# A change to a kernel

A Trainium2 kernel in raw Bass. Each change is traced through the code before it is run; then its result is given, and at the end why.

## The inputs

From the reference program:

~~~python
D_MODEL = 1024
BATCH = 1
SEQ = 512
DEPTH = 1
DEC_BATCH = 8
DEC_SEQ = 8
PAST_LEN = 1024
PAGE_SIZE = 128
HEAD_DIM = 64
ATT_WIDTH = D_MODEL // 2
RWKV_WIDTH = D_MODEL - ATT_WIDTH
N_Q_HEADS = ATT_WIDTH // HEAD_DIM
N_KV_HEADS = 2
Q_PER_KV = N_Q_HEADS // N_KV_HEADS
KV_WIDTH = N_KV_HEADS * HEAD_DIM
WINDOW = 128
ATT_BLOCK = WINDOW
ATT_SCALE = HEAD_DIM ** -0.5
N_RWKV_HEADS = RWKV_WIDTH // HEAD_DIM
D_DECAY_LORA = 64
D_AAA_LORA = 64
D_GATE_LORA = 128
D_MV_LORA = 32
RWKV_SIZES = (RWKV_WIDTH, D_DECAY_LORA, RWKV_WIDTH, RWKV_WIDTH, D_AAA_LORA, D_GATE_LORA)
N_ATT_COLS = ATT_WIDTH + 2 * KV_WIDTH
N_RWKV_COLS = sum(RWKV_SIZES)
N_IN_COLS = N_ATT_COLS + N_RWKV_COLS
DECAY_SCALE = math.exp(-0.5)
GN_EPS = 64e-5
LN_EPS = 1e-5
N_EXPERTS = 16
N_EXPERT_GROUPS = 4
EXPERTS_PER_GROUP = N_EXPERTS // N_EXPERT_GROUPS
TOP_K = 2
EXPERT_FF = D_MODEL // 2
ALPHA = (2 * DEPTH) ** 0.25
BETA = (8 * DEPTH) ** -0.25
F32 = jnp.float32
~~~

The reference program's inputs, by name, type and shape:

~~~text
x_prompt: float32 [1, 512, 1024]
x_sample: float32 [8, 8, 1024]
cache_k: float32 [1, 8, 128, 2, 64]
cache_v: float32 [1, 8, 128, 2, 64]
state_wkv: float32 [1, 8, 8, 64, 64]
state_shift: float32 [1, 8, 1024]
w_in: float32 [1, 1024, 2560]
w_vres_in: float32 [0, 1024, 32]
mu_rwkv: float32 [1, 1792]
mu_vres: float32 [0, 32]
sinks: float32 [1, 8]
decay_w0: float32 [1, 512]
decay_w2: float32 [1, 64, 512]
aaa_a0: float32 [1, 512]
aaa_a2: float32 [1, 64, 512]
vres_v0: float32 [0, 512]
vres_v2: float32 [0, 32, 512]
gate_g2: float32 [1, 128, 512]
k_k: float32 [1, 512]
k_a: float32 [1, 512]
r_k: float32 [1, 8, 64]
gn_g: float32 [1, 512]
gn_b: float32 [1, 512]
w_o: float32 [1, 1024, 1024]
ln1_g: float32 [1, 1024]
ln1_b: float32 [1, 1024]
w_router: float32 [1024, 16]
router_bias: float32 [16]
w_gate: float32 [1, 16, 1024, 512]
w_up: float32 [1, 16, 1024, 512]
w_down: float32 [1, 16, 512, 1024]
ln2_g: float32 [1, 1024]
ln2_b: float32 [1, 1024]
~~~

## The kernel

This version passes the check below. Parts that the changes do not touch are left out, as marked.

~~~python
from contextlib import ExitStack
import math
import numpy as np
import concourse.bass as bass
from concourse import mybir
ALU = mybir.AluOpType
ACT = mybir.ActivationFunctionType
AX = mybir.AxisListType.X
F32 = mybir.dt.float32
I32 = mybir.dt.int32
BF16 = mybir.dt.bfloat16
P = 128
D = 1024
KT = D // P
NP_ = 512
NS = 64
NB = 8
TS = NS // NB
NT = NP_ + NS
HD = 64
CHUNK = 64
CHUNKS = NP_ // CHUNK
# ... lines 23 to 26 left out
CAP = 128
OVER = 2 * NT // (CAP + 1)
# ... lines 29 to 40 left out
    0, 14, 28, 32, 36, 40, 44, 48, 52, 56, 64, 66, 82)
def constant_table():
    i = np.arange(P)
# ... lines 44 to 56 stand in the diff
    band = (diff >= 0) & (diff < WIN)
    t_["band"] = np.where(np.concatenate([band & (kj >= P), band], 1), 0.0, NEG)
    row = np.arange(P)
# ... lines 60 to 62 left out
    for b2 in range(2):
        dm[:, b2, :WIN] = np.where(w[None, :] > rt[:, None], 0.0, NEG)
        c = np.arange(NS)
        ok = (c[None, :] // TS == (b2 * 4 + rb)[:, None]) & (c[None, :] % TS <= rt[:, None])
        dm[:, b2, WIN:] = np.where(ok, 0.0, NEG)
    t_["bandd"] = dm.reshape(P, 384)
    t_["ident2"] = (s % HD == np.arange(HD)[None, :]).astype(float)
    t_["blk"] = (s // HD == t // HD).astype(float)
    t_["before"] = (s < t).astype(float)
    t_["ones"] = np.ones((P, P))
    t_["reset"] = np.ones((P, NT))
    t_["reset"][:, 0:NP_:CHUNK] = 0
    t_["reset"][:, NP_::TS] = 0
    t_["batch"] = (s % NS // TS == np.arange(NB)[None, :]).astype(float)
    t_["rank"] = np.tile(np.arange(float(P)), (P, 1))
    tok = np.arange(5)[None, :] * P + i[:, None]
    t_["tok_high"] = (tok // 32 * 32).astype(float)
    t_["tok_low"] = (tok % 32).astype(float)
    t_["iota4"] = np.tile(np.arange(4.0), (P, 1))
    t_["slot0"] = np.tile(np.arange(E) * float(CAP), (P, 1))
    t_["item"] = np.tile(np.arange(float(OVER)), (P, 1))
    t_["tri"] = np.tile((np.arange(E)[None, :] < np.arange(E)[:, None]).astype(float).reshape(1, -1), (P, 1))
# ... lines 85 to 99 left out
def hymba_step(nc, i_, o_):
    with ExitStack() as ctx:
        sems = {}
        def sem(name):
            if name not in sems:
                sems[name] = ctx.enter_context(nc.semaphore(name))
            return sems[name]
# ... lines 107 to 122 left out
        def C(name):
            o, w = CAT[name]
            return v2(o_const + o, w)
        ident = C("ident")
# ... lines 127 to 131 left out
        R4, K4, V4, A4, B4, SG4, G4 = (v3(o_rwkv + n * 4 * NT, 4, NT) for n in range(7))
        WA, GL = A4[:, 0, :], A4[:, 1, :]
# ... lines 134 to 143 left out
        kc = v3(u, NB, P); u += NB * P
        vc = v3(u, NB, P); u += NB * P
        kcT = v3(u, NB, P); u += NB * P
# ... lines 147 to 151 left out
        PM, PI, SQ = (v3(o_temp + 2 * n * NT, 2, NT) for n in range(3))
        mixtmp = v3(o_mixtmp, 2, 592)
        u = o_u
        TOK = [v3(u + n * 512, 4, P) for n in range(4)]; u += 2048
        BG = [v2(u + n * 1024, 1024) for n in range(2)]; u += 2048
        KG = [v2(u + n * 1024, 1024) for n in range(2)]; u += 2048
        o_x = u + 2 * 512
        NM, X, XT, W1, RHS, GH = ([v2(u + (2 * k + n) * 512, 512) for n in range(2)] for k in range(6))
        rwkv7 = v3(o_rwkv, 7, 4 * NT)
        Z0 = v4(o_temp, 4, NB, HD)
        stage = [v2(o_xt, 1024), v2(o_xt + 1024, 1024), v2(o_mixtmp, 1024), v2(o_temp + 2048, 1024)]
# ... lines 163 to 169 stand in the diff
        x1 = v3(o_rwkv + 24576, 5, D)
        xres = v3(o_rwkv + 24576 + 5 * D, 2, D)
        x1T = v3(o_mixtmp, KT, P)
# ... lines 173 to 214 left out
        x1d = nc.dram_tensor("x1_rows", [NT, D], F32).ap()
        ysd = nc.dram_tensor("expert_rows", [SLOTS, D], F32).ap()
        idxd = nc.dram_tensor("slot_token", [SLOTS, 1], I32).ap()
        def trows(i):
            return P if i < 4 else NS
# ... lines 220 to 222 left out
        ps = ctx.enter_context(nc.psum_tensor("ps", [P, 8, 512], F32))
# ... lines 224 to 227 left out
        def mix_dst(m):
            if m == 0:
                return WA
            if m == 1:
                return GL
# ... lines 233 to 246 stand in the diff
            return slice(64 * p, 64 * p + 64)
        class Tally:
            def __init__(self, eng):
                self.eng, self.n = eng, {}
            def up(self, ins, name):
                ins.then_inc(sem(name), 1)
                self.n[name] = self.n.get(name, 0) + 1
            def link(self, ins, name):
                self.up(ins, name)
                self.eng.wait_ge(sem(name), self.n[name])
# ... lines 257 to 264 left out
        def _(sp):
            sp.dma_start(ident, i_["consts"][:, 0:P]).then_inc(sem("ld_first"), 16)
# ... lines 267 to 292 left out
            sp.dma_start(o_["k_sample"].rearrange("l b w h d -> (l b w) (h d)"), Ks[0:NS, :]).then_inc(sem("kv_out"), 16)
            sp.dma_start(o_["v_sample"].rearrange("l b w h d -> (l b w) (h d)"), Vs[0:NS, :]).then_inc(sem("kv_out"), 16)
# ... lines 295 to 298 left out
            sp.dma_start(o_["shift_prompt"][0], i_["x_prompt"][0, NP_ - 1:NP_, :]).then_inc(sem("out"), 16)
            sp.dma_start(o_["shift_sample"][0], i_["x_sample"][:, TS - 1, :]).then_inc(sem("out"), 16)
# ... lines 301 to 312 left out
            sp.wait_ge(sem("so_ev"), NB + 1)
            sp.dma_start(o_["wkv_prompt"][0, 0].rearrange("h v k -> v h k"),
                         GH[1][0:HD, :].rearrange("v (h k) -> v h k", k=HD)).then_inc(sem("st_out"), 16)
            def load_residual(i):
                sp.dma_start(xres[0:P, i, :], i_["x_prompt"][0, i * P:(i + 1) * P, :]).then_inc(sem(f"ld_rows{i}"), 16)
            sp.wait_ge(sem("so_ps"), NB + 1)
# ... lines 319 to 322 left out
            sp.wait_ge(sem("st_out"), 16 * (NB + 1))
            sp.wait_ge(sem("gn_out"), 4)
            load_residual(1)
            def load_expert(e, s, ahead=True):
                for nm, W, src in (("gate", WG, i_["w_gate"]), ("up", WU, i_["w_up"]), ("down", WD, i_["w_down"])):
# ... lines 328 to 330 left out
                    sp.dma_start(W[s], w.rearrange("a (k p) n -> p (a k) n", p=P)).then_inc(sem(f"w{nm}{s}"), 16)
            load_expert(0, 0, False)
            for i in range(5):
# ... lines 334 to 338 left out
                if i + 2 < 5:
                    n = i + 2
                    src = i_["x_prompt"][0, n * P:(n + 1) * P, :] if n < 4 else i_["x_sample"].rearrange("b t d -> (b t) d")
                    sp.dma_start(xres[0:trows(n), n % 2, :], src).then_inc(sem(f"ld_rows{n % 2}"), 16)
# ... lines 343 to 349 left out
            sp.wait_ge(sem("slots"), 2)
            more = sp.value_load(flag_i[0:1, :], min_val=0, max_val=OVER)
            with sp.If(more > 0):
                sp.wait_ge(sem("down_ps"), E)
                sp.wait_ge(sem("up_ps"), E)
                def load_more(o):
                    e = sp.value_load(eid_i[0:1, bass.ds(o, 1)], min_val=0, max_val=E - 1)
                    for W, src in ((WG, i_["w_gate"]), (WU, i_["w_up"]), (WD, i_["w_down"])):
                        sp.dma_start(W[0], src[0, bass.ds(e, 1)].rearrange("a (k p) n -> p (a k) n", p=P)) \
# ... lines 359 to 373 left out
        def _(pool):
            zrow = v2(o_mixa, D)
            T = Tally(pool)
            T.link(pool.memset(zrow, 0.0), "pool_step")
# ... lines 378 to 388 stand in the diff
                           "pool_step" if w > 64 else "yt_sum")
            for j in range(4):
                y = V4[:, j, :]
                pool.wait_ge(sem("gn_y"), j + 1)
                T.link(pool.tensor_tensor(y, y, SG4[:, j, :], ALU.add), "pool_step")
                pool.tensor_tensor(mixR[:, j, :], y, G4[:, j, :], ALU.mult).then_inc(sem("gn_out"), 1)
            pool.wait_ge(sem("slots"), 1)
# ... lines 396 to 405 left out
            pool.wait_ge(sem("slots"), 2)
# ... lines 407 to 448 left out
        def _(pe):
            mm = pe.matmul
            def transpose_x():
                for n in range(10):
                    i, h = n // 2, n % 2
                    rows = P if i < 4 else 72
# ... lines 455 to 481 left out
            def lora(n):
# ... lines 483 to 492 left out
                src = (WA, WA, GL)[kind][r, :]
                b = 3 + 2 * (n % 2)
                mm(ps[:, b, :], w, src[:, 0:NP_], start=True, stop=True)
                mm(ps[:, b + 1, 0:NS], w, src[:, NP_:NT], start=True, stop=True).then_inc(sem("lora_ps"), 1)
            def kv_turn():
# ... lines 498 to 504 left out
                pe.transpose(ps[0:NS, 6, 2 * P:3 * P], kTs, ident).then_inc(sem("kv_ps"), 1)
# ... lines 506 to 598 left out
            def state_in(h):
                if h == 0:
                    pe.wait_ge(sem("ld_st"), 64)
                    pe.wait_ge(sem("post_dve"), 20)
                for n in range(8):
                    ins = pe.transpose(ps[:, 4 + h, n * HD:(n + 1) * HD], stage[h][0:HD, n * P:(n + 1) * P],
# ... lines 605 to 761 stand in the diff
                if b >= 2:
                    pe.wait_ge(sem("so_ev"), b - 1)
                for j in range(4):
                    ins = pe.transpose(ps[0:HD, 6 + b % 2, j * P:(j + 1) * P], Z0[:, j, b, :], ident)
                ins.then_inc(sem("so_ps"), 1)
            def prompt_out():
                pe.wait_ge(sem("so_ev"), 8)
                for j in range(4):
                    ins = pe.transpose(ps[0:HD, 7, j * P:(j + 1) * P], Zp[:, 7, j, :], ident)
                ins.then_inc(sem("so_ps"), 1)
            def zin(c, j, p):
                return B4[par_rows(p), j, 0:HD] if c == 1 else Zp[par_rows(p), c - 1, j, :]
            def chain(c):
                if c > 1:
                    pe.wait_ge(sem("z_ready"), c - 1)
                for p in range(2):
                    for j in range(4):
                        ins = mm(ps[par_rows(p), 1, j * HD:(j + 1) * HD], A4[par_rows(p), j, c * HD:(c + 1) * HD],
                                 zin(c, j, p), start=True, stop=True)
# ... lines 781 to 789 stand in the diff
                        pe.wait_ge(sem("z_ready"), max(1, c - 1))
                    for p in range(2):
                        ins = mm(ps[par_rows(p), (4, 5, 2, 3)[j], c * HD:(c + 1) * HD], zin(c, j, p),
                                 R4[par_rows(p), j, c * HD:(c + 1) * HD], start=True, stop=True)
                ins.then_inc(sem("y_ps"), 1)
            def head_sum_of(src, bank, name):
                mm(ps[:, bank, :], C("blk"), src[:, 0:NP_], start=True, stop=True)
                mm(ps[:, bank + 1, 0:NS], C("blk"), src[:, NP_:NT], start=True, stop=True).then_inc(sem(name), 1)
            def head_mean(j):
# ... lines 799 to 805 left out
                head_sum_of(V4[:, j, :], 0, "hm_ps")
# ... lines 807 to 813 left out
            def out_proj(i, hs, ks):
# ... lines 815 to 818 left out
                if i == 1 and 0 in ks:
                    pe.wait_ge(sem("so_ev"), NB + 1)
# ... lines 821 to 968 left out
            pe.wait_ge(sem("slots"), 2)
# ... lines 970 to 998 left out
        def _(act):
            T = Tally(act)
            A = act.activation
            for i in range(5):
                if i == 4:
                    act.wait_ge(sem("xt_ps"), 2)
                for t in (range(4) if i == 0 else (4, ) if i == 4 else ()):
                    src = i_["x_prompt"][0, t * P:(t + 1) * P, :] if t < 4 else i_["xs9"][:, :]
                    act.dma_start(xst[t % 4][0:src.shape[0], :], src).then_inc(sem(f"ld_rows{t % 4}"), 16)
# ... lines 1008 to 1036 left out
            def lora_act(n):
# ... lines 1038 to 1042 left out
                bank = 3 + 2 * (n % 2)
# ... lines 1044 to 1057 left out
            def pv_copy(n):
# ... lines 1059 to 1065 left out
                else:
                    src = ps[:, 5, 0:256].rearrange("p (b g t) -> p g b t", g=4, t=TS)
# ... lines 1068 to 1114 left out
            def states_in(h):
                act.wait_ge(sem("st_ps"), h + 1)
                if h == 0:
                    act.wait_ge(sem("prep"), 5)
# ... lines 1119 to 1153 stand in the diff
                states_in(h)
            for j in range(4):
                A(SG4[:, j, :], SG4[:, j, :], ACT.Identity, bias=par[:, GNB + j:GNB + j + 1])
            wy(4)
            act.wait_ge(sem("gt_ps"), 1)
# ... lines 1159 to 1167 stand in the diff
                T.up(A(d, ps[0:HD, 6 + min(b, 7) % 2, :], ACT.Copy), "so_ev")
            def gn_square(j):
                act.wait_ge(sem("centred"), j + 1)
                if j:
                    act.wait_ge(sem("hs_ps"), j)
                T.up(A(SQ[:, 0, :], V4[:, j, :], ACT.Square), "gsq")
            def gn_root(j):
# ... lines 1175 to 1177 left out
                T.up(A(SD[j % 2], ps[:, 2:4, :].rearrange("p a b -> p (a b)")[:, 0:NT], ACT.Sqrt,
# ... lines 1179 to 1186 left out
            for b in range(6, NB + 1):
# ... lines 1188 to 1269 left out
            act.wait_ge(sem("slots"), 2)
# ... lines 1271 to 1297 left out
        def _(dve):
# ... lines 1299 to 1351 left out
                T.link(dve.tensor_reduce(st[:, 0, :], Sn, AX, ALU.max), "dve_step")
# ... lines 1353 to 1405 left out
            def prep_c(j):
                dve.wait_ge(sem("hsum_ps"), 2 * j + 2)
                d = SG4[:, j, :] if j < 3 else SQ[:, 1, :]
                TT(d[:, 0:NP_], ps[:, 7, :], V4[:, j, 0:NP_], ALU.mult)
                T.up(TT(d[:, NP_:NT], ps[:, hsum_bank(j), 0:NS], V4[:, j, NP_:NT], ALU.mult), "bonus_read")
            for ct in range(COLT):
# ... lines 1412 to 1416 left out
                else:
# ... lines 1418 to 1429 left out
                    if k >= 4 and k % 3 == 1:
                        prep_b(k // 3 - 1, range(2, 5))
# ... lines 1432 to 1484 stand in the diff
                for cp in range(2):
                    T.up(TT(A4[:, q, 0:NP_].rearrange("p (u c k) -> p u c k", u=4, c=2)[:, :, cp, :],
                            ps[:, 6 + cp, 0:256].rearrange("p (u k) -> p u k", u=4),
                            C("ident2").unsqueeze(1).to_broadcast([P, 4, HD]), ALU.add), "post_dve")
                dve.wait_ge(sem("post_ps"), 4 * q + 4)
                for cp in range(2):
                    T.up(TT(B4[:, q, 0:NP_].rearrange("p (u c k) -> p u c k", u=4, c=2)[:, :, cp, :],
                            ps[:, 4 + cp, 0:256].rearrange("p (u k) -> p u k", u=4),
# ... lines 1493 to 1503 stand in the diff
            def z_step(c):
                dve.wait_ge(sem("z_ps"), c)
# ... lines 1506 to 1523 stand in the diff
                dve.wait_ge(sem("y_ps"), j + 1)
                T.up(TT(V4[:, j, CHUNK:NP_], ps[:, (4, 5, 2, 3)[j], CHUNK:NP_], V4[:, j, CHUNK:NP_], ALU.add), "y_ev")
            dve.wait_ge(sem("ys_ps"), 1)
            dve.wait_ge(sem("post_act"), 5)
            T.up(TT(V4[:, :, NP_:NT], ps[:, 0, 0:256].rearrange("p (u t) -> p u t", u=4), V4[:, :, NP_:NT], ALU.add),
                 "ys_ev")
            def centre(j):
                y = V4[:, j, :]
                dve.wait_ge(sem("hm_ps"), j + 1)
                T.up(STT(y, ps[:, 0:2, :].rearrange("p a b -> p (a b)")[:, 0:NT], -1.0 / HD, y, ALU.mult, ALU.add),
                     "centred")
            def scale_heads(j):
                y, s = V4[:, j, :], SD[j % 2]
                dve.wait_ge(sem("centred"), j + 1)
                dve.wait_ge(sem("var_read"), j + 1)
                T.link(dve.reciprocal(s, s), "dve_step")
# ... lines 1540 to 1609 left out
            dve.tensor_copy(BEF, C("before"))
# ... lines 1611 to 1649 left out
            T.up(dve.tensor_copy(idx_i[0:CAP, 0:E], ps[0:CAP, 2, 0:E]), "slots")
# ... lines 1651 to 1681 left out
            T.link(dve.tensor_copy(eid_i, IV[:, 1, 0:OVER]), "slots")
# ... lines 1683 to 1726 left out
            dve.wait_ge(sem("dve_step"), scaled)
# ... lines 1728 to 1751 left out
def kernel(**inputs):
# ... lines 1753 to 1784 left out
    i_ = {k[3:]: nc.dram_tensor(k, v.shape, mybir.dt.from_np(v.dtype), kind="ExternalInput").ap()
# ... lines 1786 to 1790 left out
~~~

## The check

Each version is built for the chip and then run in the instruction-level simulator with its race detector on. The run must end, and the outputs must be finite and agree with the reference within bounds. A version can fail by a data race, a semaphore race, a deadlock, NaN or inf, wrong values, a read of memory that it has not written, or a refusal by the build. The simulator fills memory that was never written with NaN and refuses most reads of bytes that still belong to an earlier tile.

## Change 1, to the kernel above

~~~diff
--- before.py
+++ after.py
@@ -44,13 +44,13 @@
     s, t = i[:, None], i[None, :]
     t_ = {}
     t_["ident"] = np.eye(P)
-    for tag, n, c in (("", P, CHUNK), ("_s", NS, TS)):
-        same = (s // c == t // c)[:, :n]
-        up = np.concatenate([(same & (s <= t[:, :n])), (same & (s < t[:, :n]))] * 2, 1).astype(float)
-        t_["upper" + tag] = up
+    sh, th = s % CHUNK, t[:, :CHUNK]
+    for tag, c in (("", CHUNK), ("_s", TS)):
+        same = sh // c == th // c
+        t_["upper" + tag] = np.concatenate([same & (sh <= th), same & (sh < th)], 1).astype(float)
     lev = []
     for m in (1, 2, 4, 8, 16, 32):
-        lev.append(((s // (2 * m) == t // (2 * m)) & (s // m % 2 == 1) & (t // m % 2 == 0)).astype(float))
+        lev.append(((sh // (2 * m) == th // (2 * m)) & (sh // m % 2 == 1) & (th // m % 2 == 0)).astype(float))
     t_["level"] = np.concatenate(lev, 1)
     kj = np.arange(2 * P)[None, :]
     diff = s + P - kj
@@ -163,7 +163,7 @@
         Zp = v4(o_xt + 4 * NT, 8, 4, HD)
         mixR = v3(o_xt, 4, NT)
         GQ = RHS[0].rearrange("p (u c) -> p u c", u=4)
-        YT = [(BG, KG)[n // 4][n // 2 % 2][NS:2 * NS, (n % 2) * 512:(n % 2) * 512 + 512] for n in range(8)]
+        YT = [BG[n // 2][:, (n % 2) * 512:(n % 2) * 512 + 512] for n in range(4)]
         SD = [SQ[:, 1, :], v2(o_x, NT)]
         wo = v3(o_ring, KT, D)
         ln1 = v3(o_xt + 4 * NT, 2, D)
@@ -233,14 +233,26 @@
             return (R4, K4, V4)[(m - 2) % 3][:, (m - 2) // 3, :]
         souts = [BG[0][:, 0:512], BG[0][:, 512:1024], BG[1][:, 0:512], BG[1][:, 512:1024],
                  KG[0][:, 0:512], KG[0][:, 512:1024], KG[1][:, 0:512], KG[1][:, 512:1024]]
-        def rows(q):
-            return P if q < 4 else NS
+        def slots(q):
+            return 4 if q < 4 else 2
         def levels(q):
             return 5 if q < 4 else 2
-        def unit(T4, q, u, r=slice(0, P)):
-            return T4[r, q, u * P:(u + 1) * P] if q < 4 else T4[r, u, NP_:NT]
+        def head_of(q, g, s, h):
+            return (g, s) if q < 4 else (h, 2 * g + s)
+        def keys(T4, q, g, s, h):
+            p, v = head_of(q, g, s, h)
+            return T4[par_rows(p), q, v * P + 64 * h:v * P + 64 * h + 64] if q < 4 else T4[par_rows(p), v, NP_:NT]
+        def toks(t, q, g, s, h):
+            p, v = head_of(q, g, s, h)
+            return t[par_rows(h), v, par_rows(p) if q < 4 else slice(0, HD)]
+        def tok_width(q):
+            return P if q < 4 else HD
         def units(T4, q):
-            return T4[:, q, 0:NP_].rearrange("p (u t) -> p u t", u=4) if q < 4 else T4[:, :, NP_:NT]
+            return T4[:, q, 0:NP_].rearrange("p (u c t) -> p c u t", u=4, c=2) if q < 4 else T4[:, :, NP_:NT]
+        def post_bank(q, b):
+            if q < 4:
+                return ps[:, b:b + 2, 0:256].rearrange("p c (u t) -> p c u t", u=4)
+            return ps[:, b, 0:256].rearrange("p (u t) -> p u t", u=4)
         def hsum_bank(j):
             return 2 if j < 3 else 6
         def par_rows(p):
@@ -378,11 +390,11 @@
             pool.wait_ge(sem("proj"), 3)
             for n in range(OVER * CAP // P):
                 pool.dma_start(ysd[E * CAP + n * P:E * CAP + (n + 1) * P, :], zrow).then_inc(sem("rows_zero"), 16)
-            for n in range(8):
+            for n in range(4):
                 y = YT[n]
                 pool.wait_ge(sem("yt_ev"), n + 1)
                 by_batch = y.rearrange("t (b v) -> t b v", b=NB)
-                own = C("batch")[NS:2 * NS].unsqueeze(2).to_broadcast([NS, NB, HD])
+                own = C("batch").unsqueeze(2).to_broadcast([P, NB, HD])
                 T.link(pool.tensor_tensor(by_batch, by_batch, own, ALU.mult), "pool_step")
                 for w in (256, 128, 64):
                     T.link(pool.tensor_tensor(y[:, 0:w], y[:, 0:w], y[:, w:2 * w], ALU.add),
@@ -605,157 +617,182 @@
                                        ident[0:HD, 0:HD])
                 ins.then_inc(sem("st_ps"), 1)
             def wy(q):
-                R, L = rows(q), levels(q)
+                S, L = slots(q), levels(q)
+                def quads():
+                    return [(s, h) for s in range(S) for h in range(2)]
                 pe.wait_ge(sem("prep"), min(q + 1, 4))
                 if q == 0:
                     pe.wait_ge(sem("mixed"), 14)
                     pe.wait_ge(sem("pv_evac"), 9)
                     pe.wait_ge(sem("bonus_read"), 3)
                 for n, T4 in enumerate((A4, B4, K4, V4)):
+                    if q and n == 0:
+                        pe.wait_ge(sem("post_act"), q)
                     if q and n == 2:
                         pe.wait_ge(sem("post_dve"), 5 * q - 4)
-                    if q and n == 3:
-                        pe.wait_ge(sem("post_act"), q)
                     for u in range(4):
-                        ins = pe.transpose(ps[0:R, n, u * P:(u + 1) * P], unit(T4, q, u), ident)
+                        if q < 4:
+                            ins = pe.transpose(ps[:, n, u * P:(u + 1) * P], T4[:, q, u * P:(u + 1) * P], ident)
+                        else:
+                            for h in range(2):
+                                r = par_rows(h)
+                                ins = mm(ps[r, n, u * HD:(u + 1) * HD], T4[r, u, NP_:NT], ident[r, r], start=True, stop=True)
                     ins.then_inc(sem("tok_ps"), 1)
                 if q:
                     pe.wait_ge(sem("post_dve"), 5 * q)
                 if q == 4:
                     pe.wait_ge(sem("st_ev"), 4)
-                for p in range(2):
-                    for u in range(4):
-                        ins = mm(ps[0:R, 4 + p, u * R:(u + 1) * R], unit(A4, q, u, par_rows(p)),
-                                 unit(B4, q, u, par_rows(p)), start=True, stop=True)
+                for g in range(2):
+                    for s, h in quads():
+                        ins = mm(ps[par_rows(h), 4 + g, s * 64:(s + 1) * 64], keys(A4, q, g, s, h), keys(B4, q, g, s, h),
+                                 start=True, stop=True)
                     ins.then_inc(sem("n_ps"), 1)
                 if q == 1:
                     head_sum(6)
                     head_sum(7)
-                def gram(T4, p, name):
-                    for u in range(4):
-                        t0 = q * NT + u * P if q < 4 else u * NT + NP_
-                        both = rwkv7[par_rows(p), 0:4:3, t0:t0 + R]
-                        c = (u % 2) * 2 * R
-                        ins = mm(ps[0:R, 2 * p + u // 2, c:c + 2 * R].rearrange("p (a b) -> p a b", a=2),
-                                 unit(T4, q, u, par_rows(p)), both, start=True, stop=True)
+                def gram(T4, g, name):
+                    for s, h in quads():
+                        p, v = head_of(q, g, s, h)
+                        t0 = q * NT + v * P + 64 * h if q < 4 else v * NT + NP_
+                        both = rwkv7[par_rows(p), 0:4:3, t0:t0 + 64]
+                        ins = mm(ps[par_rows(h), 2 * g, s * P:(s + 1) * P].rearrange("p (a b) -> p a b", a=2),
+                                 keys(T4, q, g, s, h), both, start=True, stop=True)
                     ins.then_inc(sem(name), 1)
-                for p in range(2):
-                    pe.wait_ge(sem(("tok_act", "tok_dve")[p]), 2 * q + 2)
-                    gram(B4, p, "bg_ps")
-                def turn_x(l, p, bank):
-                    pe.wait_ge(sem("x_ready"), 10 * q + 2 * l + p + 1)
-                    for u in range(4):
-                        ins = pe.transpose(ps[0:R, bank, u * R:(u + 1) * R], X[p][0:R, u * R:(u + 1) * R],
-                                           ident[0:R, 0:R])
+                for g in range(2):
+                    pe.wait_ge(sem(("tok_act", "tok_dve")[g]), 2 * q + 2)
+                    gram(B4, g, "bg_ps")
+                def turn_x(l, g, bank):
+                    pe.wait_ge(sem("x_ready"), 10 * q + 2 * l + g + 1)
+                    for s, h in quads():
+                        r, c = par_rows(h), slice(s * 64, (s + 1) * 64)
+                        ins = mm(ps[r, bank, c], X[g][r, c], ident[r, r], start=True, stop=True)
                     ins.then_inc(sem("xt2_ps"), 1)
                 if q == 1:
                     pe.wait_ge(sem("bonus_read"), 4)
-                for p in range(2):
-                    turn_x(0, p, 6 + p)
-                for p in range(2):
-                    pe.wait_ge(sem("bg_ev"), 2 * q + p + 1)
-                    gram(K4, p, "kg_ps")
+                for g in range(2):
+                    turn_x(0, g, 6 + g)
+                for g in range(2):
+                    pe.wait_ge(sem("bg_ev"), 2 * q + g + 1)
+                    gram(K4, g, "kg_ps")
                 for l in range(1, L + 1):
-                    for p in range(2):
+                    for g in range(2):
                         if l > 1:
-                            pe.wait_ge(sem("x_ready"), 10 * q + 2 * (l - 1) + p + 1)
-                        for u in range(4):
-                            nt = BG[p][0:R, u * 2 * R + R:(u + 1) * 2 * R]
-                            ins = mm(ps[0:R, 4 + p, u * R:(u + 1) * R], nt, X[p][0:R, u * R:(u + 1) * R],
-                                     start=True, stop=True)
+                            pe.wait_ge(sem("x_ready"), 10 * q + 2 * (l - 1) + g + 1)
+                        for s, h in quads():
+                            r, c = par_rows(h), slice(s * 64, (s + 1) * 64)
+                            ins = mm(ps[r, 4 + g, c], BG[g][r, s * P + 64:(s + 1) * P], X[g][r, c], start=True, stop=True)
                         ins.then_inc(sem("w1_ps"), 1)
                         if l > 1:
-                            turn_x(l - 1, p, 2 + p)
+                            turn_x(l - 1, g, 2 + g)
                     if l == 1:
-                        for p in range(2):
+                        for g in range(2):
                             pe.wait_ge(sem("kg_ev"), 2 * q + 2)
-                            for u in range(4):
-                                ak = KG[p][0:R, u * 2 * R + R:(u + 1) * 2 * R]
-                                ins = mm(ps[0:R, p, u * HD:(u + 1) * HD], ak, TOK[3][0:R, u, par_rows(p)],
-                                         start=True, stop=True)
+                            for s, h in quads():
+                                r = par_rows(h)
+                                ins = mm(ps[r, g, s * 64:(s + 1) * 64], KG[g][r, s * P + 64:(s + 1) * P],
+                                         toks(TOK[3], q, g, s, h), start=True, stop=True)
                             ins.then_inc(sem("akv_ps"), 1)
-                    for p in range(2):
-                        pe.wait_ge(sem("w1_ev"), 10 * q + 2 * (l - 1) + p + 1)
-                        pe.wait_ge(sem("xt2_ev"), 10 * q + 2 * (l - 1) + p + 1)
-                        for u in range(4):
-                            c = slice(u * R, (u + 1) * R)
+                    for g in range(2):
+                        pe.wait_ge(sem("w1_ev"), 10 * q + 2 * (l - 1) + g + 1)
+                        pe.wait_ge(sem("xt2_ev"), 10 * q + 2 * (l - 1) + g + 1)
+                        for s, h in quads():
+                            r, c = par_rows(h), slice(s * 64, (s + 1) * 64)
                             if l < L:
-                                ins = mm(ps[0:R, 6 + p, c], XT[p][0:R, c], W1[p][0:R, c], start=True, stop=True)
+                                ins = mm(ps[r, 6 + g, c], XT[g][r, c], W1[g][r, c], start=True, stop=True)
                             else:
-                                ins = mm(ps[0:R, 6 + p, c], W1[p][0:R, c], XT[p][0:R, c], start=True, stop=True)
+                                ins = mm(ps[r, 6 + g, c], W1[g][r, c], XT[g][r, c], start=True, stop=True)
                         ins.then_inc(sem("xl_ps"), 1)
-                for p in range(2):
-                    pe.wait_ge(sem("t_ready"), 2 * q + p + 1)
-                    pe.wait_ge(sem("rhs_ev"), 2 * q + p + 1)
-                    for u in range(4):
-                        ins = mm(ps[0:R, p, u * P:(u + 1) * P], XT[p][0:R, u * R:(u + 1) * R],
-                                 RHS[p][0:R, u * P:(u + 1) * P], start=True, stop=True)
+                for g in range(2):
+                    pe.wait_ge(sem("t_ready"), 2 * q + g + 1)
+                    pe.wait_ge(sem("rhs_ev"), 2 * q + g + 1)
+                    for s, h in quads():
+                        r = par_rows(h)
+                        ins = mm(ps[r, g, s * P:(s + 1) * P], XT[g][r, s * 64:(s + 1) * 64], RHS[g][r, s * P:(s + 1) * P],
+                                 start=True, stop=True)
                     ins.then_inc(sem("gh_ps"), 1)
                 pe.wait_ge(sem("gh_ev"), 2 * q + 2)
-                for p in range(2):
-                    for u in range(4):
-                        ins = mm(ps[par_rows(p), 2, u * R:(u + 1) * R], GH[p][0:R, u * P:u * P + HD],
-                                 BG[p][0:R, u * 2 * R:u * 2 * R + R], start=True, stop=True)
+                def post_out(b, g, s, h):
+                    p, v = head_of(q, g, s, h)
+                    return ps[par_rows(p), b + h if q < 4 else b, v * 64:(v + 1) * 64]
+                for s in range(S):
+                    for g in range(2):
+                        for h in range(2):
+                            r = par_rows(h)
+                            ins = mm(post_out(2, g, s, h), GH[g][r, s * P:s * P + HD], BG[g][r, s * P:s * P + 64],
+                                     start=True, stop=True)
                 ins.then_inc(sem("post_ps"), 1)
-                for p in range(2):
-                    for u in range(4):
-                        o = ps[par_rows(p), 3, u * R:(u + 1) * R]
-                        mm(o, GH[p][0:R, u * P + HD:(u + 1) * P], BG[p][0:R, u * 2 * R:u * 2 * R + R],
-                           start=True, stop=False)
-                        ins = mm(o, TOK[3][0:R, u, par_rows(p)], KG[p][0:R, u * 2 * R:u * 2 * R + R],
-                                 start=False, stop=True)
+                for s in range(S):
+                    for g in range(2):
+                        for h in range(2):
+                            r = par_rows(h)
+                            mm(post_out(0, g, s, h), GH[g][r, s * P + HD:(s + 1) * P], BG[g][r, s * P:s * P + 64],
+                               start=True, stop=False)
+                        for h in range(2):
+                            r = par_rows(h)
+                            ins = mm(post_out(0, g, s, h), toks(TOK[3], q, g, s, h), KG[g][r, s * P:s * P + 64],
+                                     start=False, stop=True)
                 ins.then_inc(sem("post_ps"), 1)
                 if q < 4:
-                    for cp in range(2):
-                        r = slice(64 * cp, 64 * cp + 64)
+                    for u in range(4):
                         for p in range(2):
-                            for u in range(4):
+                            for cp in range(2):
+                                r = par_rows(cp)
                                 ins = mm(ps[par_rows(p), 6 + cp, u * HD:(u + 1) * HD], GH[p][r, u * P:u * P + HD],
                                          TOK[1][r, u, par_rows(p)], start=True, stop=True)
-                    ins.then_inc(sem("post_ps"), 1) if cp else None
-                    for cp in range(2):
-                        r = slice(64 * cp, 64 * cp + 64)
+                    ins.then_inc(sem("post_ps"), 1)
+                    for u in range(4):
                         for p in range(2):
-                            for u in range(4):
-                                o = ps[par_rows(p), 4 + cp, u * HD:(u + 1) * HD]
-                                mm(o, TOK[1][r, u, par_rows(p)], GH[p][r, u * P + HD:(u + 1) * P],
-                                   start=True, stop=False)
-                                ins = mm(o, TOK[2][r, u, par_rows(p)], TOK[3][r, u, par_rows(p)],
-                                         start=False, stop=True)
+                            for cp in range(2):
+                                r = par_rows(cp)
+                                mm(ps[par_rows(p), 4 + cp, u * HD:(u + 1) * HD], TOK[1][r, u, par_rows(p)],
+                                   GH[p][r, u * P + HD:(u + 1) * P], start=True, stop=False)
+                            for cp in range(2):
+                                r = par_rows(cp)
+                                ins = mm(ps[par_rows(p), 4 + cp, u * HD:(u + 1) * HD], TOK[2][r, u, par_rows(p)],
+                                         TOK[3][r, u, par_rows(p)], start=False, stop=True)
                     ins.then_inc(sem("post_ps"), 1)
             def sample_states():
-                for p in range(2):
-                    for u in range(4):
-                        ins = mm(ps[par_rows(p), 6, u * HD:(u + 1) * HD], TOK[0][0:NS, u, par_rows(p)],
-                                 XT[p][0:NS, u * NS:(u + 1) * NS], start=True, stop=True)
+                for u in range(4):
+                    for p in range(2):
+                        r = par_rows(p)
+                        ins = mm(ps[r, 6, u * HD:(u + 1) * HD], TOK[0][r, u, 0:HD],
+                                 XT[u // 2][r, (u % 2) * 64:(u % 2) * 64 + 64], start=True, stop=True)
                 ins.then_inc(sem("gt_ps"), 1)
                 pe.wait_ge(sem("gt_ev"), 1)
-                for n in range(8):
-                    u, p = n // 2, n % 2
-                    if n >= 2:
-                        pe.wait_ge(sem("um_ev"), n - 1)
-                        pe.wait_ge(sem("yt_ev"), n - 1)
-                    mm(ps[:, 4 + p, :], GQ[par_rows(p), u, :],
-                       Z0[par_rows(p), u].rearrange("p b v -> p (b v)"), start=True, stop=True).then_inc(sem("u_ps"), 1)
-                    if n >= 1:
-                        chain(n)
-                        z1(n - 1)
-                z1(7)
+                for u in range(4):
+                    if u >= 2:
+                        pe.wait_ge(sem("um_ev"), u - 1)
+                        pe.wait_ge(sem("yt_ev"), u - 1)
+                    for part, bank in ((0, 2 + u % 2), (1, 4 + u % 2)):
+                        for p in range(2):
+                            r = par_rows(p)
+                            ins = mm(ps[r, bank, :], GQ[r, u, part * 64:part * 64 + 64],
+                                     Z0[r, u].rearrange("p b v -> p (b v)"), start=True, stop=True)
+                        ins.then_inc(sem("u_ps"), 1)
+                    if u >= 1:
+                        z1(u - 1)
+                    chain(2 * u + 1)
+                    if u < 3:
+                        chain(2 * u + 2)
+                z1(3)
             def sample_y():
-                for n in range(8):
-                    u, p = n // 2, n % 2
-                    pe.wait_ge(sem("yt_sum"), n + 1)
-                    ins = mm(ps[par_rows(p), 0, u * NS:(u + 1) * NS], YT[n][:, 0:HD], C("ident2")[NS:2 * NS, :],
-                             start=True, stop=True)
+                for u in range(4):
+                    pe.wait_ge(sem("yt_sum"), u + 1)
+                    for p in range(2):
+                        r = par_rows(p)
+                        ins = mm(ps[r, 0, u * NS:(u + 1) * NS], YT[u][r, 0:HD], C("ident2")[r, :], start=True, stop=True)
                 ins.then_inc(sem("ys_ps"), 1)
-            def z1(n):
-                u, p = n // 2, n % 2
-                pe.wait_ge(sem("um_ev"), n + 1)
-                if u >= 2 and p == 0:
+            def z1(u):
+                pe.wait_ge(sem("um_ev"), u + 1)
+                if u >= 2:
                     pe.wait_ge(sem("z1_ev"), u - 1)
-                o = ps[par_rows(p), 6 + u % 2, :]
-                mm(o, TOK[1][0:NS, u, par_rows(p)], W1[p][0:NS, :], start=True, stop=False)
-                mm(o, TOK[2][0:NS, u, par_rows(p)], NM[p][0:NS, :], start=False, stop=True).then_inc(sem("z1_ps"), 1)
+                for p in range(2):
+                    r = par_rows(p)
+                    mm(ps[r, 6 + u % 2, :], TOK[1][r, u, 0:HD], W1[u % 2][r, :], start=True, stop=False)
+                for p in range(2):
+                    r = par_rows(p)
+                    ins = mm(ps[r, 6 + u % 2, :], TOK[2][r, u, 0:HD], NM[u % 2][r, :], start=False, stop=True)
+                ins.then_inc(sem("z1_ps"), 1)
             def sample_out(b):
                 if b == 0:
                     pe.wait_ge(sem("z1_ev"), 4)
@@ -781,9 +818,8 @@
                 ins.then_inc(sem("z_ps"), 1)
             def y_of(j):
                 if j == 0:
-                    pe.wait_ge(sem("um_ev"), 8)
-                    pe.wait_ge(sem("yt_ev"), 8)
-                if j == 3:
+                    pe.wait_ge(sem("um_ev"), 4)
+                    pe.wait_ge(sem("yt_ev"), 4)
                     pe.wait_ge(sem("post_act"), 5)
                 for c in range(1, CHUNKS):
                     if j == 0:
@@ -1119,35 +1155,37 @@
                 T.up(A(Z0[:, :, 2 * h:2 * h + 2, :],
                        ps[:, 4 + h, :].rearrange("p (b j v) -> p j b v", b=2, v=HD), ACT.Copy), "st_ev")
             def wy(q):
-                R, L = rows(q), levels(q)
+                S, L = slots(q), levels(q)
+                W, w = 64 * S, tok_width(q)
                 if q == 0:
                     act.wait_ge(sem("kv_out"), 64)
                 for n in range(2):
                     act.wait_ge(sem("tok_ps"), 4 * q + n + 1)
-                    T.up(A(TOK[n][0:R], ps[0:R, n, :].rearrange("p (u c) -> p u c", u=4), ACT.Copy), "tok_act")
+                    T.up(A(TOK[n][:, :, 0:w], ps[:, n, 0:4 * w].rearrange("p (u c) -> p u c", u=4), ACT.Copy), "tok_act")
                 act.wait_ge(sem("tok_act"), 2 * q + 1)
                 if q == 1:
                     prep_norm(3)
-                def xt_copy(l, p, bank):
-                    act.wait_ge(sem("xt2_ps"), 10 * q + 2 * l + p + 1)
+                def rhs(g):
+                    return RHS[g][:, 0:2 * W].rearrange("p (s c) -> p s c", c=P)
+                def xt_copy(l, g, bank):
+                    act.wait_ge(sem("xt2_ps"), 10 * q + 2 * l + g + 1)
                     if l:
-                        act.wait_ge(sem("xl_ps"), 10 * q + 2 * (l - 1) + p + 1)
-                    T.up(A(XT[p][0:R, 0:4 * R], ps[0:R, bank, 0:4 * R], ACT.Copy), "xt2_ev")
-                for p in range(2):
-                    xt_copy(0, p, 6 + p)
-                    A(RHS[p].rearrange("p (u c) -> p u c", u=4)[0:R, :, 0:HD], TOK[0][0:R, :, par_rows(p)], ACT.Copy)
-                for p in range(2):
-                    act.wait_ge(sem("akv_ps"), 2 * q + p + 1)
-                    T.up(A(RHS[p].rearrange("p (u c) -> p u c", u=4)[0:R, :, HD:P],
-                           ps[0:R, p, 0:256].rearrange("p (u c) -> p u c", u=4), ACT.Copy), "rhs_ev")
+                        act.wait_ge(sem("xl_ps"), 10 * q + 2 * (l - 1) + g + 1)
+                    T.up(A(XT[g][:, 0:W], ps[:, bank, 0:W], ACT.Copy), "xt2_ev")
+                for g in range(2):
+                    xt_copy(0, g, 6 + g)
+                    A(rhs(g)[:, :, 0:HD], TOK[0][:, :, par_rows(g)] if q < 4 else TOK[0][:, 2 * g:2 * g + 2, 0:HD], ACT.Copy)
+                for g in range(2):
+                    act.wait_ge(sem("akv_ps"), 2 * q + g + 1)
+                    T.up(A(rhs(g)[:, :, HD:P], ps[:, g, 0:W].rearrange("p (s c) -> p s c", c=HD), ACT.Copy), "rhs_ev")
                 for l in range(1, L):
-                    for p in range(2):
-                        xt_copy(l, p, 2 + p)
-                for p in range(2):
-                    act.wait_ge(sem("gh_ps"), 2 * q + p + 1)
-                    T.up(A(GH[p][0:R, :], ps[0:R, p, :], ACT.Copy), "gh_ev")
+                    for g in range(2):
+                        xt_copy(l, g, 2 + g)
+                for g in range(2):
+                    act.wait_ge(sem("gh_ps"), 2 * q + g + 1)
+                    T.up(A(GH[g][:, 0:2 * W], ps[:, g, 0:2 * W], ACT.Copy), "gh_ev")
                 act.wait_ge(sem("post_ps"), 4 * q + 2)
-                T.up(A(units(V4, q), ps[:, 3, 0:4 * R].rearrange("p (u c) -> p u c", u=4), ACT.Copy), "post_act")
+                T.up(A(units(V4, q), post_bank(q, 0), ACT.Copy), "post_act")
             for q in range(4):
                 wy(q)
             for h in range(4):
@@ -1159,9 +1197,9 @@
             A(GQ[:, :, 0:NS], ps[:, 6, 0:256].rearrange("p (u c) -> p u c", u=4), ACT.Copy)
             act.wait_ge(sem("post_dve"), 21)
             T.up(A(GQ[:, :, NS:P], R4[:, :, NP_:NT], ACT.Copy), "gt_ev")
-            for n in range(8):
-                act.wait_ge(sem("u_ps"), n + 1)
-                T.up(A(YT[n], ps[NS:2 * NS, 4 + n % 2, :], ACT.Copy), "yt_ev")
+            for u in range(4):
+                act.wait_ge(sem("u_ps"), 2 * u + 2)
+                T.up(A(YT[u], ps[:, 4 + u % 2, :], ACT.Copy), "yt_ev")
             def state_copy(b):
                 act.wait_ge(sem("so_ps"), b + 1)
                 d = souts[b][0:HD, :] if b < NB else GH[1][0:HD, :]
@@ -1432,53 +1470,51 @@
                         prep_c(k // 3 - 1)
             T.up(dve.memset(gn_eps, GN_EPS), "zeroed")
             def wy(q):
-                R, L = rows(q), levels(q)
+                S, L = slots(q), levels(q)
+                W, w = 64 * S, tok_width(q)
                 tag = "" if q < 4 else "_s"
                 if q == 0:
                     dve.wait_ge(sem("kv_out"), 64)
                     dve.wait_ge(sem("pv_ps"), 9)
-                up4 = C("upper" + tag)[0:R]
+                up = C("upper" + tag).unsqueeze(1).to_broadcast([P, S, P])
                 lev = C("level").rearrange("p (l c) -> p l c", l=6)
                 def b4(a):
-                    return a[0:R, 0:4 * R].rearrange("p (u c) -> p u c", u=4)
+                    return a[:, 0:W].rearrange("p (s c) -> p s c", c=64)
                 def lv(l):
-                    return lev[0:R, l, 0:R].unsqueeze(1).to_broadcast([R, 4, R])
+                    return lev[:, l, :].unsqueeze(1).to_broadcast([P, S, 64])
                 for n in range(2, 4):
                     dve.wait_ge(sem("tok_ps"), 4 * q + n + 1)
-                    T.up(dve.tensor_copy(TOK[n][0:R], ps[0:R, n, :].rearrange("p (u c) -> p u c", u=4)), "tok_dve")
-                for p in range(2):
-                    dve.wait_ge(sem("n_ps"), 2 * q + p + 1)
-                    T.link(TT(b4(X[p]), b4(ps[:, 4 + p, :]), lv(0), ALU.mult), "dve_step")
-                    T.up(TT(b4(X[p]), b4(X[p]), ident[0:R, 0:R].unsqueeze(1).to_broadcast([R, 4, R]), ALU.add),
-                         "x_ready")
+                    T.up(dve.tensor_copy(TOK[n][:, :, 0:w], ps[:, n, 0:4 * w].rearrange("p (u c) -> p u c", u=4)), "tok_dve")
+                for g in range(2):
+                    dve.wait_ge(sem("n_ps"), 2 * q + g + 1)
+                    T.link(TT(b4(X[g]), b4(ps[:, 4 + g, :]), lv(0), ALU.mult), "dve_step")
+                    T.up(TT(b4(X[g]), b4(X[g]), C("ident2").unsqueeze(1).to_broadcast([P, S, 64]), ALU.add), "x_ready")
                 if q == 1:
                     prep_c(3)
                 for G, pn, en in ((BG, "bg_ps", "bg_ev"), (KG, "kg_ps", "kg_ev")):
-                    for p in range(2):
-                        dve.wait_ge(sem(pn), 2 * q + p + 1)
-                        T.up(TT(G[p][0:R, 0:8 * R].rearrange("p (a b) -> p a b", a=2),
-                                ps[0:R, 2 * p:2 * p + 2, 0:4 * R],
-                                up4.unsqueeze(1).to_broadcast([R, 2, 4 * R]), ALU.mult), en)
+                    for g in range(2):
+                        dve.wait_ge(sem(pn), 2 * q + g + 1)
+                        T.up(TT(G[g][:, 0:2 * W].rearrange("p (s c) -> p s c", c=P),
+                                ps[:, 2 * g, 0:2 * W].rearrange("p (s c) -> p s c", c=P), up, ALU.mult), en)
                 for l in range(1, L + 1):
-                    for p in range(2):
-                        dve.wait_ge(sem("w1_ps"), 10 * q + 2 * (l - 1) + p + 1)
+                    for g in range(2):
+                        dve.wait_ge(sem("w1_ps"), 10 * q + 2 * (l - 1) + g + 1)
                         if l > 1:
-                            dve.wait_ge(sem("xl_ps"), 10 * q + 2 * (l - 2) + p + 1)
-                        T.up(TT(b4(W1[p]), b4(ps[:, 4 + p, :]), lv(l), ALU.mult), "w1_ev")
+                            dve.wait_ge(sem("xl_ps"), 10 * q + 2 * (l - 2) + g + 1)
+                        T.up(TT(b4(W1[g]), b4(ps[:, 4 + g, :]), lv(l), ALU.mult), "w1_ev")
                     if q == 1:
                         prep_b(3, (l - 1, ))
                         if l == 5:
                             dve.wait_ge(sem("bonus_read"), 4)
                             T.link(dve.tensor_copy(SG4[:, 3, :], SQ[:, 1, :]), "prep")
-                    for p in range(2):
-                        dve.wait_ge(sem("xl_ps"), 10 * q + 2 * (l - 1) + p + 1)
+                    for g in range(2):
+                        dve.wait_ge(sem("xl_ps"), 10 * q + 2 * (l - 1) + g + 1)
                         if l < L:
-                            T.up(TT(b4(X[p]), b4(ps[:, 6 + p, :]), b4(X[p]), ALU.add), "x_ready")
+                            T.up(TT(b4(X[g]), b4(ps[:, 6 + g, :]), b4(X[g]), ALU.add), "x_ready")
                         else:
-                            T.up(TT(b4(XT[p]), b4(ps[:, 6 + p, :]), b4(XT[p]), ALU.add), "t_ready")
+                            T.up(TT(b4(XT[g]), b4(ps[:, 6 + g, :]), b4(XT[g]), ALU.add), "t_ready")
                 dve.wait_ge(sem("post_ps"), 4 * q + 1)
-                T.up(TT(units(R4, q), ps[:, 2, 0:4 * R].rearrange("p (u c) -> p u c", u=4), units(R4, q), ALU.add),
-                     "post_dve")
+                T.up(TT(units(R4, q), post_bank(q, 2), units(R4, q), ALU.add), "post_dve")
                 if q == 4:
                     return
                 dve.wait_ge(sem("post_ps"), 4 * q + 3)
@@ -1493,11 +1529,11 @@
                             PL[:, q, cp:8:2].unsqueeze(2).to_broadcast([P, 4, HD]), ALU.mult), "post_dve")
             for q in range(5):
                 wy(q)
-            batch = C("batch")[0:NS].unsqueeze(2).to_broadcast([NS, NB, HD])
+            batch = C("batch").unsqueeze(2).to_broadcast([P, NB, HD])
             def bv(a):
-                return a[0:NS, :].rearrange("p (b v) -> p b v", b=NB)
+                return a.rearrange("p (b v) -> p b v", b=NB)
             def z1_copy(u):
-                dve.wait_ge(sem("z1_ps"), 2 * u + 2)
+                dve.wait_ge(sem("z1_ps"), u + 1)
                 Zu = Z0[:, u]
                 T.link(TT(Zu, ps[:, 6 + u % 2, :].rearrange("p (b v) -> p b v", b=NB), Zu, ALU.add), "dve_step")
                 T.up(TT(Zu, Zu, PL[:, u, 8:16].unsqueeze(2).to_broadcast([P, NB, HD]), ALU.mult), "z1_ev")
@@ -1506,18 +1542,19 @@
                 T.link(TT(Zp[:, c], ps[:, 1, 0:256].rearrange("p (j v) -> p j v", j=4),
                           PL[:, :, c:c + 1].to_broadcast([P, 4, HD]), ALU.mult), "dve_step")
                 T.up(TT(Zp[:, c], Zp[:, c], B4[:, :, c * HD:(c + 1) * HD], ALU.add), "z_ready")
-            for n in range(8):
-                u, p = n // 2, n % 2
-                dve.wait_ge(sem("u_ps"), n + 1)
-                if n >= 2:
-                    dve.wait_ge(sem("z1_ps"), n - 1)
-                H = GH[p][0:NS, u * P + HD:(u + 1) * P].unsqueeze(1).to_broadcast([NS, NB, HD])
-                T.link(TT(bv(W1[p]), bv(ps[:, 4 + p, :]), H, ALU.add), "dve_step")
-                TT(bv(NM[p]), TOK[3][0:NS, u, par_rows(p)].unsqueeze(1).to_broadcast([NS, NB, HD]), batch, ALU.mult)
-                T.up(TT(bv(W1[p]), bv(W1[p]), batch, ALU.mult), "um_ev")
-                if n >= 1:
-                    z_step(n)
-                if p == 0 and u >= 1:
+            for u in range(4):
+                dve.wait_ge(sem("u_ps"), 2 * u + 1)
+                if u >= 2:
+                    dve.wait_ge(sem("z1_ps"), u - 1)
+                k = u % 2
+                hc = GH[u // 2][:, k * P + HD:(k + 1) * P].unsqueeze(1).to_broadcast([P, NB, HD])
+                T.link(TT(bv(W1[k]), bv(ps[:, 2 + k, :]), hc, ALU.add), "dve_step")
+                TT(bv(NM[k]), TOK[3][:, u, 0:HD].unsqueeze(1).to_broadcast([P, NB, HD]), batch, ALU.mult)
+                T.up(TT(bv(W1[k]), bv(W1[k]), batch, ALU.mult), "um_ev")
+                z_step(2 * u + 1)
+                if u < 3:
+                    z_step(2 * u + 2)
+                if u >= 1:
                     z1_copy(u - 1)
             z1_copy(3)
             for j in range(4):
~~~

### Trace

1. Hunks in the diff's order.
 - Tables: `upper`, `upper_s` become [128, 128] and `level` becomes 6 × 64 columns, modulo 64 on both axes.
 - `YT`: four [128, 512] pieces of `BG`, where eight used rows 64:128 of `BG` and `KG`.
 - Helpers: `rows` and `unit` go; `slots`, `head_of`, `keys`, `toks`, `tok_width` and `post_bank` arrive.
 - Pool: four rounds over 128 rows.
 - PE `wy`: 64×64 blocks on two partition halves; the `post_act` wait moves from n = 3 to n = 0; the second post product moves from bank 3 to banks 0/1.
 - PE sample part: banks 2/3 and 4/5, `u_ps` twice and `z1_ps` once per u. `y_of`: counts 4.
 - ACT and DVE: the matching widths, banks and counts.

2. Tables. `sh` is [128, 1] and `th` is [1, 64], so `upper` is [inclusive | strict], 64 columns each. `gram` streams `rwkv7[..., 0:4:3, t0:t0+64]`, that is R then A, so inclusive masks R and strict masks A. Level m=32 keeps rows 32..63 against columns 0..31. In the old table the chunk mask zeroed the cross-chunk blocks of a 128 unit, so nothing is lost. The `CAT` construction and the DMA cut of the rest of `consts` are left out.

3. Head mapping. For q=0, g=1, s=2, h=1, `head_of` gives (1, 2): `keys` reads rows 64:128, columns 2·128+64..+64, and `toks` reads rows 64:128, slot 2, columns 64:128. That is chunk 1, parity 1. For q=4, g=1, s=0, h=1 it gives (1, 2): `keys` takes rows 64:128 of `T4[:, 2, NP_:NT]`, and `toks` takes rows 64:128, slot 2, columns 0:64. The sample tok matmul with `ident[r, r]` writes exactly that place, and the copies use w=64. Agreed.

4. Do the small products keep their meaning? `n_ps` gives [a token, b token]; `ident2` adds the identity per half. `turn_x` multiplies by `ident[r, r]`, giving X transposed. `w1` uses the A half, `s*P + 64:(s+1)*P`. The akv output has 4 × 64 columns for q<4 and 2 × 64 for q=4, equal to `0:W`. gh is 512 or 256 wide, equal to `0:2*W`. All the forms fit one bank.

5. PSUM turnover in `wy`.
 - Banks 0/1 at q=1: ACT reads V's post product from both; `post_act` ≥ q now stands before the transpose into bank 0. This closes the moved product.
 - Banks 2/3: R's post product is read under `post_dve` 5(q−1)+1 = 5q−4, waited at n = 2.
 - Gram banks 0 and 2: `tok_act` ≥ 2q+2 covers 0/1, `tok_dve` ≥ 2q+2 covers 2/3. K gram waits `bg_ev`; akv into 0/1 waits both `kg_ev`.
 - Post into 0/1 follows `gh_ev` ≥ 2q+2; into 2/3 follows the last `xt2_ev`; into 6/7 follows `t_ready`; into 4/5 follows `w1_ev`.

6. Accumulation flags. The Trainium skill's PSUM page says a first matmul clears written-bits of the whole bank in the quadrants it writes. For q<4, `post_out(0, ...)` opens bank 0 rows g and bank 1 rows g, then closes both before another start. For q=4 the two open groups are in rows 0:64 and 64:128 of bank 0: different quadrants. The state products open banks 4 and 5 and close them likewise. `z1` opens rows 0:64 and 64:128, then adds. No group is cleared while open.

7. Row tiles. The same page warns of two PE writes from different row tiles into one bank × quadrant. With q<4, post inputs sit on rows h and outputs in bank 2+h or h; states have rows cp and bank 6+cp. `n_ps` and `gram` use rows g with banks 4+g and 2g. The others have input half equal to output half, apart from the second state product, with rows cp and bank 4+cp. No adjacent pair collides.

8. Operands. `units(R4, q)` is [P, 2, 4, 64], three free dimensions; the skill describes tensor_tensor as three 3-D patterns, and dim 0 is separate as the partitions. The output c=h, u=v ordering matches `post_bank`. Only one tensor input is in PSUM. Pool touches only SBUF `YT` and `C("batch")`, whose `s % NS` serves both halves.

9. Sample products. GT uses `XT[u // 2]`, slot u%2, matching v=2g+s. U lands in bank 2+u%2 and RZ in 4+u%2. Bank 2 last held R's post: ACT waits `post_dve` 21 before `gt_ev`, and PE waits `gt_ev`. At u=2 PE needs `um_ev` ≥ 1 and `yt_ev` ≥ 1, which release banks 2 and 4. DVE overwrites `W1[0]` and `NM[0]` at u=2 after `z1_ps` ≥ 1, so z1(0) has read them.

10. Can this loop lock?
 - u=0: PE posts `u_ps` 1, 2, then chain(1); chain(2) waits `z_ready` 1. DVE does um 1, z_step(1), z_step(2).
 - u=1: `u_ps` 3, 4, z1(0) on `um_ev` 1, chains 3 and 4. DVE does um 2, steps 3 and 4, z1_copy(0) on `z1_ps` 1.
 - u=3: z1(2) waits `um_ev` 3 and `z1_ev` 1; chain(7). Last, z1(3) waits `um_ev` 4 and `z1_ev` 2, the latter from z1_copy(1) in DVE's u=2.
 
 It ends. ACT's waits are 2, 4, 6, 8, and PE posts 8.

11. `y_of(0)` waits `um_ev` 4 and `yt_ev` 4, the new totals, which free banks 2..5. `sample_y` writes bank 0. Could ACT still read its post product there? `gt_ev` comes after that read in ACT's strict FIFO, and PE has waited on it.

12. `YT` against `souts`. `YT[0]` is `BG[0][:, 0:512]` on all rows, and `state_copy` writes `souts[b][0:HD, :]`, rows 0:64 of the same columns for b=0..3. The old YT rows 64:128 were disjoint. Is a copy after `sample_y`? `state_copy(b)` waits `so_ps` b+1, incremented by `sample_out(b)`. If PE issues `sample_y` first, its in-order matmuls, behind `yt_sum` 4, protect the rows. If `sample_out(0)` is first, ACT may overwrite rows under Pool. The PE call order and ACT's calls for b<6 are left out, so this stays open. DVE needs `ys_ps` before any `centre`, which puts `sample_y` ahead of every `centre` at least.

13. Other buffers: `BG` is last read by the wy(4) post before `u_ps`; `GQ` in `RHS[0]` is written after `gt_ps`, past gh's reads; `hc` reads `GH[u // 2]`, slot u%2, the sample layout.

14. Every printed count, bank and index closes. The riskiest new access is `YT` on rows 0:64 sharing `BG` with `souts`; `ins.then_inc(sem("so_ps"), 1)` with `act.wait_ge(sem("so_ps"), b + 1)` closes it only if `sample_y` is issued earlier. No printed line shows a violation, so the forecast is a pass; a data race there is the leading alternative.

Verdict before the run: it passes the check (chance of passing: 69 in 100).

### Result

The version passed the check. It also gave the right result on a Trainium2 chip.

## Why change 1 passed

A near version was refused by the build:

~~~text
AssertionError: matmul: the stationary operand (lhsT) lowers to [[51434, 128], [0, 2], [1, 64]], which must be a [K, M] pattern with exactly one free dimension (got 3 dims including the partition dim); slice or rearrange lhsT so its free dims merge (the compiler back end: "RHS AP can only have one free dimension")
  line 1826, in kernel: hymba_step(nc, i_, o_)
  line 458, in hymba_step: @block.tensor
  line 866, in _: wy(4)
  line 633, in wy: ins = pe.transpose(ps[:, n, u * P:(u + 1) * P], src, ident)
~~~

From that version to this one:

~~~diff
--- before.py
+++ after.py
@@ -245,5 +245,7 @@
         def toks(t, q, g, s, h):
             p, v = head_of(q, g, s, h)
-            return t[par_rows(h), v, par_rows(p)]
+            return t[par_rows(h), v, par_rows(p) if q < 4 else slice(0, HD)]
+        def tok_width(q):
+            return P if q < 4 else HD
         def units(T4, q):
             return T4[:, q, 0:NP_].rearrange("p (u c t) -> p c u t", u=4, c=2) if q < 4 else T4[:, :, NP_:NT]
@@ -630,6 +632,10 @@
                         pe.wait_ge(sem("post_dve"), 5 * q - 4)
                     for u in range(4):
-                        src = T4[:, q, u * P:(u + 1) * P] if q < 4 else                             T4[:, u, NP_:NT].unsqueeze(1).to_broadcast([P, 2, NS])
-                        ins = pe.transpose(ps[:, n, u * P:(u + 1) * P], src, ident)
+                        if q < 4:
+                            ins = pe.transpose(ps[:, n, u * P:(u + 1) * P], T4[:, q, u * P:(u + 1) * P], ident)
+                        else:
+                            for h in range(2):
+                                r = par_rows(h)
+                                ins = mm(ps[r, n, u * HD:(u + 1) * HD], T4[r, u, NP_:NT], ident[r, r], start=True, stop=True)
                     ins.then_inc(sem("tok_ps"), 1)
                 if q:
@@ -750,5 +756,5 @@
                     for p in range(2):
                         r = par_rows(p)
-                        ins = mm(ps[r, 6, u * HD:(u + 1) * HD], TOK[0][r, u, r],
+                        ins = mm(ps[r, 6, u * HD:(u + 1) * HD], TOK[0][r, u, 0:HD],
                                  XT[u // 2][r, (u % 2) * 64:(u % 2) * 64 + 64], start=True, stop=True)
                 ins.then_inc(sem("gt_ps"), 1)
@@ -783,8 +789,8 @@
                 for p in range(2):
                     r = par_rows(p)
-                    mm(ps[r, 6 + u % 2, :], TOK[1][r, u, r], W1[u % 2][r, :], start=True, stop=False)
+                    mm(ps[r, 6 + u % 2, :], TOK[1][r, u, 0:HD], W1[u % 2][r, :], start=True, stop=False)
                 for p in range(2):
                     r = par_rows(p)
-                    ins = mm(ps[r, 6 + u % 2, :], TOK[2][r, u, r], NM[u % 2][r, :], start=False, stop=True)
+                    ins = mm(ps[r, 6 + u % 2, :], TOK[2][r, u, 0:HD], NM[u % 2][r, :], start=False, stop=True)
                 ins.then_inc(sem("z1_ps"), 1)
             def sample_out(b):
@@ -1151,10 +1157,10 @@
             def wy(q):
                 S, L = slots(q), levels(q)
-                W = 64 * S
+                W, w = 64 * S, tok_width(q)
                 if q == 0:
                     act.wait_ge(sem("kv_out"), 64)
                 for n in range(2):
                     act.wait_ge(sem("tok_ps"), 4 * q + n + 1)
-                    T.up(A(TOK[n], ps[:, n, :].rearrange("p (u c) -> p u c", u=4), ACT.Copy), "tok_act")
+                    T.up(A(TOK[n][:, :, 0:w], ps[:, n, 0:4 * w].rearrange("p (u c) -> p u c", u=4), ACT.Copy), "tok_act")
                 act.wait_ge(sem("tok_act"), 2 * q + 1)
                 if q == 1:
@@ -1169,10 +1175,5 @@
                 for g in range(2):
                     xt_copy(0, g, 6 + g)
-                    if q < 4:
-                        A(rhs(g)[:, :, 0:HD], TOK[0][:, :, par_rows(g)], ACT.Copy)
-                    else:
-                        for h in range(2):
-                            r = par_rows(h)
-                            A(rhs(g)[r, :, 0:HD], TOK[0][r, 2 * g:2 * g + 2, r], ACT.Copy)
+                    A(rhs(g)[:, :, 0:HD], TOK[0][:, :, par_rows(g)] if q < 4 else TOK[0][:, 2 * g:2 * g + 2, 0:HD], ACT.Copy)
                 for g in range(2):
                     act.wait_ge(sem("akv_ps"), 2 * q + g + 1)
@@ -1471,5 +1472,5 @@
             def wy(q):
                 S, L = slots(q), levels(q)
-                W = 64 * S
+                W, w = 64 * S, tok_width(q)
                 tag = "" if q < 4 else "_s"
                 if q == 0:
@@ -1484,5 +1485,5 @@
                 for n in range(2, 4):
                     dve.wait_ge(sem("tok_ps"), 4 * q + n + 1)
-                    T.up(dve.tensor_copy(TOK[n], ps[:, n, :].rearrange("p (u c) -> p u c", u=4)), "tok_dve")
+                    T.up(dve.tensor_copy(TOK[n][:, :, 0:w], ps[:, n, 0:4 * w].rearrange("p (u c) -> p u c", u=4)), "tok_dve")
                 for g in range(2):
                     dve.wait_ge(sem("n_ps"), 2 * q + g + 1)
@@ -1549,7 +1550,5 @@
                 hc = GH[u // 2][:, k * P + HD:(k + 1) * P].unsqueeze(1).to_broadcast([P, NB, HD])
                 T.link(TT(bv(W1[k]), bv(ps[:, 2 + k, :]), hc, ALU.add), "dve_step")
-                for p in range(2):
-                    r = par_rows(p)
-                    TT(bv(NM[k])[r], TOK[3][r, u, r].unsqueeze(1).to_broadcast([64, NB, HD]), batch[r], ALU.mult)
+                TT(bv(NM[k]), TOK[3][:, u, 0:HD].unsqueeze(1).to_broadcast([P, NB, HD]), batch, ALU.mult)
                 T.up(TT(bv(W1[k]), bv(W1[k]), batch, ALU.mult), "um_ev")
                 z_step(2 * u + 1)
~~~

The sample turn in `wy(4)` was the easiest place to break. The 64×64 packing needs the sample tokens of head half h on rows `par_rows(h)`. The near version got both halves by using `T4[:, u, NP_:NT].unsqueeze(1).to_broadcast([P, 2, NS])` as the data of `pe.transpose`. That data is the stationary operand, and the message gives its pattern as `[[51434, 128], [0, 2], [1, 64]]`. The step-0 dimension cannot merge with the step-1 dimension, so two free dimensions remain where the builder requires exactly one. The rule comes from the message.

The passing version issues `mm(ps[r, n, u * HD:(u + 1) * HD], T4[r, u, NP_:NT], ident[r, r], start=True, stop=True)` for each half. Its stationary operand has 64 rows and one free run of 64.

The output is then 64 columns per u instead of 128, so every reader has to follow. `tok_width(q)` narrows the ACT and DVE copies to `0:4 * w`, `toks` returns `slice(0, HD)` at q = 4, and the sample products read `0:HD` of `TOK`.

Reuse of banks 0/1 is kept by the `post_act` wait at n = 0. In the small products each bank × quadrant is fed from one row half at a time, which respects the PSUM page's row-tile rule.

The trace in hindsight. The forecast was right. Step 3 decided most of it: it matched the sample matmul's placement, `toks` and width 64. Steps 5 to 7 and 10 recount correctly: `5q−4`, `z1_ev` 1 and 2, eight `u_ps`. Step 8, on operands, did not test the stationary operand's free dimensions, which is where the near version was refused. Step 12 rested on left-out call order for `YT` and `souts`; the clean run under the race detector settles it for the simulated program. The right result on the chip agrees with that but proves no order.

To carry over. When matmuls are repacked into 64×64 blocks, check that each stationary operand, including the data of a transpose, merges to one free dimension. If a broadcast is replaced by per-half matmuls, follow the narrower output through every copy and slice.
